# A change to a kernel

A Trainium2 kernel in raw Bass. Each change is traced through the code before it is run; then its result is given, and at the end why.

## The inputs

From the reference program:

~~~python
D_MODEL = 1024
BATCH = 1
SEQ = 512
DEPTH = 1
GRID_W = 64
CTX_LEN = 256
MIX_WIDTH = D_MODEL
RWKV_WIDTH = MIX_WIDTH // 2
HEAD_SIZE = 64
RWKV_HEADS = RWKV_WIDTH // HEAD_SIZE
FNET_WIDTH = MIX_WIDTH - RWKV_WIDTH
FNET_GROUPS = 8
FNET_GROUP_W = FNET_WIDTH // FNET_GROUPS
DECAY_LORA = 64
ICLR_LORA = 64
GATE_LORA = 128
N_DIR = 2
SHIFT_WIDTH = 3 * RWKV_WIDTH + N_DIR * (DECAY_LORA + ICLR_LORA + GATE_LORA)
IN_WIDTH = SHIFT_WIDTH + FNET_WIDTH
N_EXPERTS = 32
TOP_K = 4
D_FF = D_MODEL
SWIGLU_LIMIT = 7.0
SWIGLU_ALPHA = 1.702
EXPERT_BLOCK = 128
DEEPNORM_ALPHA = (2.0 * DEPTH) ** 0.25
DEEPNORM_BETA = (8.0 * DEPTH) ** -0.25
LN_EPS = 1e-5
GN_EPS = 64e-5
DEPTH_2 = 2
HEAD_DIM = 64
Q_BLOCK = 128
ROPE_THETA = 10000.0
EPS = 1e-6
NSA_HEADS = 8
NSA_KV_GROUPS = 2
NSA_CMP_LEN = 32
NSA_CMP_STRIDE = 16
NSA_CMP_HIDDEN = 128
NSA_SEL_LEN = 64
NSA_SEL_TOPK = 16
NSA_WINDOW = 512
FORCE_SCORE = 1e9
NSA_WIDTH = NSA_HEADS * HEAD_DIM
NSA_KV_WIDTH = NSA_KV_GROUPS * HEAD_DIM
def setup_inputs(seed=0):
    out = dict(first_inputs(seed))
    for name, value in second_inputs(seed + 1).items():
        if name != "x":
            out[name + "_2"] = value
    return out
def setup_inputs(seed=0):
    import zlib
    import numpy as np
    out = dict(_drawn_inputs(seed))
    spreads = {}
    factors = {'c_ctx': 2.88,
     'b_ada': 3.591,
     'w2_decay': 8.0,
     'a0': 3.39,
     'a2_iclr': 3.948,
     'r_k': 7.457,
     'k_k': 5.135,
     'k_a': 5.708,
     'gn_g': 8.0,
     'gn_b': 8.0,
     'b_fno': 8.0,
     'b_router': 8.0,
     'b1': 8.0,
     'b2': 8.0,
     'norm_g_2': 3.075,
     'mem_norm_g_2': 8.0,
     'nsa_q_norm_2': 8.0,
     'nsa_k_norm_2': 8.0,
     'cmp_pe_k_2': 8.0,
     'cmp_pe_v_2': 4.24,
     'fox_q_norm_2': 8.0,
     'fox_k_norm_2': 8.0,
     'mem_q_norm_2': 8.0,
     'mem_k_norm_2': 8.0}
    for name, (base, spread) in spreads.items():
        noise = np.random.default_rng([zlib.crc32(name.encode()), seed]).standard_normal(out[name].shape)
        drawn = base * np.exp(spread * noise) if base else spread * noise
        out[name] = __import__('jax').numpy.asarray(drawn.astype(out[name].dtype))
    for name, factor in factors.items():
        out[name] = (out[name] * factor).astype(out[name].dtype)
    return out
~~~

## The kernel

This version passes the check below. Parts that the changes do not touch are left out, as marked.

~~~python
from contextlib import ExitStack, contextmanager
import numpy as np
import concourse.bass as bass
from concourse import mybir
F32 = mybir.dt.float32
F32R = mybir.dt.float32r
I32 = mybir.dt.int32
U32 = mybir.dt.uint32
ALU = mybir.AluOpType
ACT = mybir.ActivationFunctionType
AX_X = mybir.AxisListType.X
P = 128
D = 1024
KD = D // P
SEQ = 512
CTX = 256
TT = SEQ // P
ALLT = SEQ + CTX
TA = ALLT // P
# ... lines 20 to 22 left out
HS = 64
SHIFT = 2048
FN = 512
E = 32
TOPK = 4
CH = 64
NCH = ALLT // CH
LATCH = SEQ // CH
LN_EPS = 1e-5
GN_EPS = 64e-5
RMS_EPS = 1e-6
ALPHA = 2.0 ** 0.25
# ... lines 35 to 40 left out
ROW_PIECES = (((0, 512),), ((640, 768), (512, 640), (768, 896), (1024, 1152)), ((1816, 2328),), ((2328, 2840),), ((3872, 4384),),
              ((896, 1024), (1152, 1280), (1280, 1304), (3352, 3360)), ((2840, 3352),))
ROW_PLACE = ((0, 0), (0, 512), (0, 1024), (0, 1536), (0, 2048), (1, 0), (1, 288))
# ... lines 44 to 49 stand in the diff
    f = np.arange(P)[None, :]
    same = (p // CH) == (f // CH)
# ... lines 52 to 103 left out
        at, where, parts = 0, {}, []
# ... lines 105 to 122 left out
        sems = [keep.enter_context(nc.semaphore(n)) for n in names]
# ... lines 124 to 128 left out
def bc(ap, axis, n):
    ap = ap.unsqueeze(axis)
    shape = list(ap.shape)
    shape[axis] = n
    return ap.to_broadcast(shape)
# ... lines 134 to 150 left out
        def _(dve):
            for g in range(0, len(groups), 2):
                dve.wait_ge(turned, g + 1)
                dst, src = copies(dve, g)
                dve.tensor_copy(dst, src if dst.ndim == 2 else src.rearrange("p (a b) -> p a b", a=dst.shape[1])).then_inc(evac_v, 1)
        @block.scalar
        def _(act):
            for g in range(1, len(groups), 2):
                act.wait_ge(turned, g + 1)
                dst, src = copies(act, g)
                act.activation(dst, src if dst.ndim == 2 else src.rearrange("p (a b) -> p a b", a=dst.shape[1]), ACT.Copy).then_inc(evac_a, 1)
# ... lines 162 to 172 left out
        def _(act):
            for g in range(len(groups)):
                act.wait_ge(turned, g + 1)
                act.activation(hi[:, g, :], bank[g % 4][:, :], ACT.Copy).then_inc(hi_done, 1)
        @block.vector
        def _(dve):
            for g in range(len(groups)):
                dve.wait_ge(hi_done, g + 1)
                dve.tensor_tensor(lo[:, g, :], bank[g % 4][:, :], hi[:, g, :].bitcast(F32), ALU.subtract).then_inc(lo_done, 1)
def turn_apart(nc, bank, ident, groups):
    with stage(nc, "turned", "hi_done", "lo_done") as (block, turned, hi_done, lo_done):
# ... lines 184 to 187 left out
        def _(pe):
            for g, (srcs, _, _) in enumerate(groups):
# ... lines 190 to 193 left out
                last.then_inc(turned, 1)
        @block.scalar
        def _(act):
            for g, (_, hi, _) in enumerate(groups):
                act.wait_ge(turned, g + 1)
                act.activation(hi, shaped(g, hi), ACT.Copy).then_inc(hi_done, 1)
        @block.vector
        def _(dve):
# ... lines 202 to 229 stand in the diff
    nq = 12
    both = 4
    mod_names = [f"ada_in{i}" for i in range(nb)]
    with stage(nc, *mod_names, "tab_in", "mix_in", "x_in", "ln_in", "c_in", "bias_in", "sig_ready", "cleared", "wide_ready", "prod", "kept", "full",
               "full_out", "var_ready", "root_ready", "normed", "spilled", "mod_spilled", "dve_step") as sems:
        block, ada_in = sems[0], sems[1:1 + nb]
        (tab_in, mix_in, x_in, ln_in, c_in, bias_in, sig_ready, cleared, wide_ready, prod, kept, full, full_out, var_ready, root_ready, normed,
         spilled, mod_spilled, dve_step) = sems[1 + nb:]
# ... lines 238 to 304 left out
                dve.tensor_tensor(T["part"][:, n % 2, :], bank[n % 4][:, :], T["adab"][:, n * 512:(n + 1) * 512], ALU.add).then_inc(kept, 1)
# ... lines 306 to 311 left out
                done(dve.tensor_tensor(x[:, t, :], x[:, t, :], T["gain"][:, :], ALU.mult))
                dve.tensor_tensor(x[:, t, :], x[:, t, :], T["bias"][:, :], ALU.add).then_inc(normed, 1)
# ... lines 314 to 325 left out
        def _(pe):
            pe.wait_ge(wide_ready, 1)
            pe.wait_ge(mix_in, 16)
            def spread(n):
                pe.wait_ge(kept, n + 1)
                for i, (m, v) in enumerate(jobs):
                    if m == n:
                        if i >= 4:
                            pe.wait_ge(full_out, i - 3)
                        pe.matmul(bank[4 + i % 4][:, :], S(f"row{v}"), T["part"][:, n % 2, :], start=True, stop=True).then_inc(full, 1)
            for n in range(nq):
                pe.wait_ge(ada_in[n % nb], 16 * (n // nb + 1))
                if n >= 4:
                    pe.wait_ge(kept, n - 3)
                for k in range(KD):
                    j = k % 4
                    last = pe.matmul(bank[n % 4][32 * j:32 * j + 32, :], T["cpad"][:, k, :], ring[n % nb][:, k, :],
                                     start=(k < 4), stop=(k >= 4))
                last.then_inc(prod, 1)
# ... lines 345 to 357 stand in the diff
        for d in range(2):
            v = A[name][0, d] if name != "r_k" else A[name][0, d].rearrange("h n -> (h n)")
# ... lines 360 to 368 left out
def project_in(nc, A, bank, T, H, ring, whi, wlo, F, rows_out, cleared):
# ... lines 370 to 372 left out
    with stage(nc, *names, "mu_in", "mu_ready", "lat", "ctx", "padded", "kept", "dve_step", "padded_used", "shift_done", "squashed", "w_hi", "w_lo",
               "wf_zeroed", "tab_in", "par_in") as sems:
        block, w_in = sems[0], sems[1:1 + nb]
        mu_in, mu_ready, lat, ctx, padded, kept, dve_step, padded_used, shift_done, squashed, w_hi, w_lo, wf_zeroed, tab_in, par_in = sems[1 + nb:]
# ... lines 377 to 491 left out
def rwkv_prepare(nc, ps, T, W, c):
    S = T["s"]
# ... lines 494 to 499 left out
        def _(pool):
            pool.tensor_copy(W["w2"][:, :], T["w2"][:, bass.ts(c, P)]).then_inc(cur, 1)
            pool.tensor_copy(W["a2"][:, :], T["a2"][:, bass.ts(c, P)]).then_inc(cur, 1)
            pool.tensor_copy(par[:, :], T["par"][:, c, :]).then_inc(cur, 1)
            pool.tensor_copy(W["v"][:, :], T["mT"][:, c + 8, :]).then_inc(cur, 1)
            pool.wait_ge(cur, 4)
# ... lines 506 to 553 left out
            done(dve.tensor_scalar(W["kk"][:, :], k, par[:, 6:7], None, ALU.mult))
# ... lines 555 to 572 left out
            done(dve.tensor_tensor(W["kk"][:, :], W["kk"][:, :], W["t0"][:, :], ALU.mult))
# ... lines 574 to 578 left out
                dve.scalar_tensor_tensor(out=W["rk"][:, d, :], in0=kd[:, 0:SEQ], scalar=par[:, 4 + d:5 + d],
                                         in1=r[:, 0:SEQ], op0=ALU.mult, op1=ALU.mult).then_inc(rk_ready, 1)
                done(dve.tensor_tensor(a, a, W["kk"][:, :], ALU.mult))
# ... lines 582 to 586 left out
                done(dve.scalar_tensor_tensor(out=ar[:, :, 0, :], in0=tiles(W["kk"][:, :]), scalar=-1.0,
                                              in1=tiles(W["e1"][:, d, :]), op0=ALU.mult, op1=ALU.mult))
# ... lines 589 to 592 left out
    S = T["s"]
# ... lines 594 to 620 left out
        def _(pool):
            eye = bc(S("eye2"), 1, 8)
            for g in range(nq):
                pool.tensor_copy(xt[g].rearrange("p (u s) -> p u s", u=8), eye).then_inc(eyes, 1)
                pool.tensor_copy(x[g].rearrange("p (u s) -> p u s", u=8), eye).then_inc(eyes, 1)
# ... lines 626 to 910 left out
def rwkv_output(nc, ps, T, W, c):
    S = T["s"]
# ... lines 913 to 928 left out
        def _(act):
            act.wait_ge(var_in, 1)
            act.activation(W["var"][:, :], W["var"][:, :], ACT.Sqrt).then_inc(root, 1)
            act.wait_ge(turned, 1)
            act.activation(T["mixT"][:, c, :], ps[:, 2, :], ACT.Copy).then_inc(act_step, 1)
            act.wait_ge(act_step, 1)
# ... lines 935 to 958 left out
def fourier(nc, ps, T, B):
    F = T["b"]
    with stage(nc, "chan", "chan_out", "pos", "pos_out", "maps", "maps_out") as (block, chan, chan_out, pos, pos_out, maps, maps_out):
        @block.vector
        def _(dve):
            for j in range(4):
                dve.wait_ge(maps, j + 1)
                dve.tensor_scalar(T["mixT"][:, 4 + j, :], ps[:, 6 + j % 2, :], B["bf"][:, j:j + 1], None, ALU.add).then_inc(maps_out, 1)
# ... lines 967 to 992 left out
        def _(act):
            for i in range(2 * TT):
                act.wait_ge(chan, i + 1)
                act.activation(B["f12"][:, i % 2, i // 2, :], ps[:, i % 2, :], ACT.Copy).then_inc(chan_out, 1)
# ... lines 997 to 1056 stand in the diff
            done.n += TT
            dve.wait_ge(dve_step, done.n)
            dve.tensor_tensor(T["g4"][:, :, :], R["m8"][:, :, 0:TOPK], bc(R["m8"][:, :, 0], 2, TOPK), ALU.subtract).then_inc(top, 1)
            for tt in range(TT):
                dve.max_index(R["i8"][:, tt, :], R["m8"][:, tt, :], R["lg"][:, tt, :]).then_inc(dve_step, 1)
# ... lines 1062 to 1070 left out
            dve.tensor_reduce(R["sel"][:, :, :], by_expert, AX_X, ALU.add).then_inc(sel, 1)
            dve.wait_ge(e4, 1)
# ... lines 1073 to 1075 left out
            g4 = T["g4"][:, :, :].rearrange("p t k -> p (t k)")
            done(dve.tensor_tensor(R["part"][:, :, :], R["eq"][:, :, :], bc(g4, 2, E), ALU.mult))
# ... lines 1078 to 1085 stand in the diff
            done(dve.tensor_copy(R["nblki"][:, :], R["nblk"][:, :]))
            done(dve.tensor_tensor_scan(R["first"][:, :], S("ones")[:, 0:E], R["nblk"][:, :], 0.0, ALU.mult, ALU.add))
            done(dve.tensor_tensor(R["first"][:, :], R["first"][:, :], R["nblk"][:, :], ALU.subtract))
            def chosen(dst, per_token_expert):
                done(dve.tensor_tensor(part, eq, per_token_expert, ALU.mult))
                done(dve.tensor_reduce(dst, R["part"][:, :, :], AX_X, ALU.add))
# ... lines 1092 to 1098 left out
            done(dve.scalar_tensor_tensor(out=R["low"][:, :], in0=R["low"][:, :], scalar=-64.0, in1=R["rank"][:, :], op0=ALU.mult, op1=ALU.add))
            done(dve.tensor_tensor(R["who"][:, :, :], bc(S("iota")[:, 0:64], 1, JK), bc(R["low"][:, :], 2, 64), ALU.is_equal))
            who = R["who"][:, :, :].rearrange("p (t k) s -> p t (k s)", k=TOPK)
# ... lines 1102 to 1108 stand in the diff
    if s < 8:
        return w1[:, 2 * (s % 4):2 * (s % 4) + 2, (s // 4) * D:(s // 4 + 1) * D]
    return w2[:, 2 * (s - 8):2 * (s - 8) + 2, :]
def experts(nc, A, ps, T, R, M, raw_in, stored, cleared, gathered, rows_in, rows_out):
    S = T["s"]
    NP, NS, EU = 12, RING, RING // int(np.gcd(RING, 12))
    HT = 64
    TURNED, ROWS_T = 5, 3
    WIDE = (0, 1)
    OUT = 2
    with stage(nc, "used", "indexed", "picked", "bias_done", "turned", "x_out", "biased", "mixed", "sig", "acted", "at", "at_out",
               "y_out", "written") as (
            block, used, indexed, picked, bias_done, turned, x_out, biased, mixed, sig, acted, at, at_out, y_out, written):
        def counter(eng, name, first=0):
            r = eng.alloc_register(name)
            eng.reg_mov(r, first)
            return r, lambda top=MAXB - 1: eng.snap(r, min_val=first, max_val=top)
# ... lines 1126 to 1128 left out
        def _(sp):
            r, now = counter(sp, "sp_blocks")
            def reload(e, j, count):
                sp.reg_add(r, r, blocks_of(sp, e))
                w = now(MAXB)
                for s in range(count):
# ... lines 1135 to 1140 stand in the diff
                    reload(i * EU + j, j, NP)
            for e in range(whole * EU, E):
                left = E * NP - NS - NP * e
                if left > 0:
                    reload(e, e % EU, min(NP, left))
        @block.gpsimd
# ... lines 1147 to 1153 stand in the diff
                with pool.Fori(0, blocks_of(pool, e)) as _:
                    w = now()
                    pool.wait_ge(turned, w + 1)
                    pool.tensor_tensor(M["index"][:, :], R["list"][:, bass.ds(w, 1)], M["none"][:, :], ALU.add).then_inc(indexed, 1)
# ... lines 1158 to 1167 left out
        def _(pe):
# ... lines 1169 to 1173 left out
            def turn_rows(w):
# ... lines 1175 to 1177 left out
                for k in range(1, KD):
                    mm = pe.transpose(ps[:, TURNED, k * HT:(k + 1) * HT], M["xrow"][:, k * P:(k + 1) * P], eye)
                mm.then_inc(turned, 1)
            def expert(i, j):
                e = i * EU + j
                with pe.Fori(0, blocks_of(pe, e)) as _:
                    w = now()
                    def bias(p):
# ... lines 1186 to 1283 left out
                        dve.tensor_tensor(M["arow"][:, p, :], li, M["arow"][:, p, :], ALU.mult).then_inc(acted, 1)
# ... lines 1285 to 1287 left out
def combine(nc, A, ps, T, x, G, spill, rows, rows_out):
    S = T["s"]
# ... lines 1290 to 1292 left out
        def _(sp):
            sp.dma_start(G["b2"][:, :], A["b2"][0]).then_inc(b2_in, 16)
            sp.dma_start(G["gate"][:, :], spill[:, 7168:8192]).then_inc(par_in, 16)
            sp.dma_start(x[:, :, :], spill[:, 0:4096].rearrange("p (t d) -> p t d", t=TT)).then_inc(x_in, 16)
            sp.dma_start(G["gain"][:, :], A["ln2_g"][0].partition_broadcast(P)).then_inc(par_in, 16)
            sp.dma_start(G["bias"][:, :], A["ln2_b"][0].partition_broadcast(P)).then_inc(par_in, 16)
        @block.gpsimd
        def _(pool):
            for j in range(TT * TOPK):
                pool.indirect_dma_start(G["row"][:, j, :], None, rows_out, bass.IndirectOffsetOnAxis(ap=T["slot"][:, j:j + 1], axis=0)).then_inc(rows[j // TOPK], 16)
# ... lines 1303 to 1317 left out
        mv = G["stats"][:, 0:2 * TT].rearrange("p (t s) -> p t s", s=2)
        six = G["stats"][:, 16:16 + 12 * TT].rearrange("p (t h s) -> p t h s", h=2, s=6)
        @block.scalar
        def _(act):
            for t in range(TT):
                act.wait_ge(var_ready, t + 1)
                act.activation(mv[:, t, 1:2], mv[:, t, 1:2], ACT.Sqrt).then_inc(root_ready, 1)
# ... lines 1325 to 1333 left out
                done(dve.tensor_tensor(f, ps[:, 2 * t:2 * t + 2, :].rearrange("p a b -> p (a b)"), G["gate"][:, :], ALU.mult))
# ... lines 1335 to 1343 left out
                done(dve.tensor_tensor(x[:, t, :], x[:, t, :], G["gain"][:, :], ALU.mult))
                done(dve.tensor_tensor(x[:, t, :], x[:, t, :], G["bias"][:, :], ALU.add))
# ... lines 1346 to 1355 left out
        def _(act):
            for src, hi, _ in jobs:
                act.activation(hi, src, ACT.Copy).then_inc(hi_done, 1)
        @block.vector
        def _(dve):
            for i, (src, hi, lo) in enumerate(jobs):
                dve.wait_ge(hi_done, i + 1)
                dve.tensor_tensor(lo, src, hi.bitcast(F32), ALU.subtract).then_inc(lo_done, 1)
            dve.wait_ge(lo_done, len(jobs))
def split_jobs(src, hi, lo, n, step=2):
    return [(src[:, i:i + step, :], hi[:, i:i + step, :], lo[:, i:i + step, :]) for i in range(0, n, step)]
# ... lines 1367 to 1371 left out
    with stage(nc, *[f"raw_in{i}" for i in range(nr)], "hi_done", "lo_done", "used", "prod", "prod_out") as sems:
        block, raw_in, (hi_done, lo_done, used, prod, prod_out) = sems[0], sems[1:1 + nr], sems[1 + nr:]
        @block.sync
        def _(sp):
            for q in range(count):
                n, part = q // parts, q % parts
                if q >= nr:
                    sp.wait_ge(lo_done, q - nr + 1)
                sp.dma_start(raw[q % nr][:, :, 0:width(n)], w_piece(n)[:, step * part:step * part + step, :]).then_inc(raw_in[q % nr], 16)
# ... lines 1381 to 1434 left out
    normed = [(place[n][:, :, a:b].rearrange("p t (h s) -> p t h s", s=size), gains, size) for n, a, b, gains, size in (
        (0, 0, 512, [(0, 8, L["qg"][:, :])], HS), (1, 256, 512, [(0, 2, L["kg"][:, 1, :]), (2, 2, L["kg"][:, 2, :])], HS),
        (2, 0, 512, [(0, 8, L["fqg"][:, :])], HS), (3, 0, 512, [(0, 8, L["fkg"][:, :])], HS), (4, 0, 512, [(0, 4, L["mqg"][:, :])], P))]
    turned = [place[0].rearrange("p t (h s) -> p t h s", s=HS), place[1][:, :, 128:512].rearrange("p t (h s) -> p t h s", s=HS)]
    count = parts * len(pieces)
    landed = {q: 16 * sum(len(pieces[p // parts]) for p in range(q % nr, q + 1, nr)) for q in range(count)}
    with stage(nc, *[f"raw_in{i}" for i in range(nr)], "hi_done", "lo_done", "used", "prod", "prod_out", "sig", "silu_out", "mean_in", "root", "dve_step") as sems:
        block, raw_in, (hi_done, lo_done, used, prod, prod_out, sig, silu_out, mean_in, root, dve_step) = sems[0], sems[1:1 + nr], sems[1 + nr:]
# ... lines 1443 to 1588 left out
def rms_rows(nc, h, x, gain, tmp, ss, n, width=D):
# ... lines 1590 to 1611 left out
        def _(sp):
            for dst, src in loads:
                sp.dma_start(dst, src).then_inc(loaded, 16)
            if loads:
                sp.wait_ge(loaded, 16 * len(loads))
        at, spans = 0, []
        for src, dsts, gain, size in jobs:
# ... lines 1619 to 1642 left out
        def _(act):
            act.wait_ge(mean_in, 1)
            act.activation(r[0:jobs[0][0].shape[0], 0:at], r[0:jobs[0][0].shape[0], 0:at], ACT.Sqrt).then_inc(root, 1)
def rope(nc, T, views, tmp):
    S = T["s"]
# ... lines 1648 to 1668 left out
        S = T["s"]
# ... lines 1670 to 1715 left out
    S = T["s"]
# ... lines 1717 to 1756 left out
        def _(act):
            act.wait_ge(shifted, 1)
            act.activation(s3, s3, ACT.Exp).then_inc(expd, 1)
            act.wait_ge(pt, 1)
            act.activation(Z["cpT"][:, :, :], ps[:, 2:4, :], ACT.Copy).then_inc(pt_out, 1)
            act.wait_ge(pt_out, 1)
def attention(nc, ps, T, Z, units, outs, loads=()):
    S = T["s"]
# ... lines 1765 to 1768 left out
        def _(sp):
            for dst, src in loads:
                sp.dma_start(dst, src).then_inc(loaded, 16)
            if loads:
                sp.wait_ge(loaded, 16 * len(loads))
# ... lines 1774 to 1858 left out
                    done(dve.tensor_tensor(rs, rs, u["gate"], ALU.mult))
# ... lines 1860 to 1874 left out
    S = T["s"]
# ... lines 1876 to 1923 left out
    with stage(nc, *[f"raw_in{i}" for i in range(nr)], "hi_done", "lo_done", "used", "gates", "branch", "sg", "mul", "dve_step") as sems:
        block, raw_in, (hi_done, lo_done, used, gates, branch, sg, mul, dve_step) = sems[0], sems[1:1 + nr], sems[1 + nr:]
# ... lines 1926 to 2021 left out
        def _(dve):
            Chain(dve, dve_step)(dve.tensor_tensor(x, x, y, ALU.add))
def load_stage(nc, pairs):
    with stage(nc, "moved") as (block, moved):
        @block.sync
        def _(sp):
            for dst, src in pairs:
                sp.dma_start(dst, src).then_inc(moved, 16)
            sp.wait_ge(moved, 16 * len(pairs))
def split_ring(s, sb, tag, place, step, n):
    raw = [place[:, step * i:step * i + step, :] for i in range(12 // step)]
    hi = [sb(s, f"{tag}hi{i}", [P, step, 512], F32R) for i in range(n)]
    lo = [sb(s, f"{tag}lo{i}", [P, step, 512], F32R) for i in range(n)]
    return raw, hi, lo
def copy_evac(dst):
    def evac(act, n, m, psum):
        return act.activation(dst(n, m), psum, ACT.Copy)
    return evac
def tiles4(dst, src, cols, nt):
# ... lines 2041 to 2046 left out
def program(nc, A, out):
    spill = nc.dram_tensor("kept_rows", (P, 8192), F32).ap()
    rows_in = nc.dram_tensor("expert_in", (SEQ, D), F32).ap()
    rows_out = nc.dram_tensor("expert_out", (64 * MAXB, D), F32).ap()
    with ExitStack() as top:
        def sb(ctx, name, shape, dt=F32):
            return ctx.enter_context(nc.sbuf_tensor(name, shape, dt))
        top.enter_context(nc.allow_non_contiguous_dma(reason="vectors of a few thousand elements, channel by partition"))
        psum = top.enter_context(nc.psum_tensor("ps", [P, 8, 512], F32))
        ps = psum[:, :, :]
        bank = [psum[:, i, :] for i in range(8)]
        T = {}
# ... lines 2059 to 2063 left out
        cleared = top.enter_context(nc.semaphore("rows_cleared"))
        gathered = top.enter_context(nc.semaphore("rows_gathered"))
# ... lines 2066 to 2071 stand in the diff
            T["mixT"] = sb(mix, "mixT", [P, KD, SEQ])
            with ExitStack() as mt:
# ... lines 2074 to 2098 left out
                            T["part"] = sb(s, "part", [P, 2, 512])
                            T["gain"] = sb(s, "gain", [P, D])
                            T["bias"] = sb(s, "bias", [P, D])
                            T["stats"] = sb(s, "stats", [P, 96])
# ... lines 2103 to 2130 left out
                with ExitStack() as s:
# ... lines 2132 to 2136 left out
                    with nc.Fori(0, 4) as c:
# ... lines 2138 to 2157 left out
                        with ExitStack() as q:
                            for n, shape in {"mean": [P, 16], "var": [P, 16], "big": [P, 1024], "rw": [P, TT, P]}.items():
# ... lines 2160 to 2185 stand in the diff
            T["slot"] = sb(route, "row_slot", [P, TT * TOPK], U32)
            T["gT"] = sb(route, "gT", [E, SEQ])
            with ExitStack() as moe:
# ... lines 2189 to 2246 stand in the diff
                nc.all_engine_barrier()
            with ExitStack() as s:
                G = {n: sb(s, "c_" + n, shape) for n, shape in {"row": [P, TT * TOPK, D], "weight": [P, TT * TOPK, P], "gate": [P, D], "gain": [P, D], "bias": [P, D], "b2": [E, D],
# ... lines 2250 to 2255 left out
            def _(dve):
                dve.tensor_copy(T["mask"][:, 0, :], ident).then_inc(copied, 1)
                dve.tensor_copy(T["mask"][:, 1, :], T["s"]("causal")).then_inc(copied, 1)
                dve.tensor_copy(T["headrow"][:, :], T["s"]("headrow")).then_inc(copied, 1)
                dve.wait_ge(copied, 3)
# ... lines 2261 to 2266 left out
def layer(nc, A, ps, bank, T, x, l, sb):
    S = T["s"]
    ident = S("ident")
    with ExitStack() as lay:
# ... lines 2271 to 2274 left out
        hT = sb(lay, "hT3", [P, KD, SEQ])
# ... lines 2276 to 2295 left out
                def _(dve):
                    dve.tensor_scalar(L["qg"][:, :], L["qg"][:, :], HS ** -0.5, None, ALU.mult).then_inc(scaled, 1)
                    dve.tensor_scalar(L["fqg"][:, :], L["fqg"][:, :], HS ** -0.5, None, ALU.mult).then_inc(scaled, 1)
                    dve.tensor_scalar(L["mqg"][:, :], L["mqg"][:, :], P ** -0.5, None, ALU.mult).then_inc(scaled, 1)
                    dve.wait_ge(scaled, 3)
# ... lines 2301 to 2456 left out
~~~

## The check

Each version is built for the chip and then run in the instruction-level simulator with its race detector on. The run must end, and the outputs must be finite and agree with the reference within bounds. A version can fail by a data race, a semaphore race, a deadlock, NaN or inf, wrong values, a read of memory that it has not written, or a refusal by the build. The simulator fills memory that was never written with NaN and refuses most reads of bytes that still belong to an earlier tile. The race detector takes semaphore waits and drains, with what follows from them, as order. Queue order serves between TensorE's matmuls and transposes, except in the row-tile case below; on another engine it does not order a compute instruction's write after an earlier compute instruction's read, whatever the distance. It also counts as data races, when nothing orders them, two engines on one PSUM bank and 32-partition quadrant, reads included; two matmuls from different row tiles of one tiling mode into one bank and quadrant; and two Pool instructions in which different Q7 cores both read or both write the same 16 partitions, the cores being counted from each operand's start partition. A wait on an engine's compute instruction covers its earlier compute instructions. Most reads of SBUF or PSUM bytes last written under another tensor's name are refused, padding included.

## Change 1, to the kernel above

~~~diff
--- before.py
+++ after.py
@@ -44,6 +44,8 @@
 SILU_PIECES = ((1304, 1816), (3360, 3872), (4384, 4896))
 NCMP = 31
 RING = 16
+EARLY = 10
+RING_AT = 229344 - RING * 8192
 MAXB = 64
 def constants():
     p = np.arange(P)[:, None]
@@ -202,28 +204,6 @@
             for g, (_, hi, lo) in enumerate(groups):
                 dve.wait_ge(hi_done, g + 1)
                 dve.tensor_tensor(lo, shaped(g, lo), hi.bitcast(F32), ALU.subtract).then_inc(lo_done, 1)
-def layer_norm_stage(nc, x, n, gain, bias, stats, eps=LN_EPS):
-    mv = stats[:, 0:2 * n].rearrange("p (t s) -> p t s", s=2)
-    six = stats[:, 16:16 + 12 * n].rearrange("p (t h s) -> p t h s", h=2, s=6)
-    with stage(nc, "dve_step", "var_ready", "root_ready") as (block, dve_step, var_ready, root_ready):
-        @block.vector
-        def _(dve):
-            done = Chain(dve, dve_step)
-            for t in range(n):
-                for h in range(2):
-                    done(dve.bn_stats(six[:, t, h, :], x[:, t, h * 512:(h + 1) * 512]))
-                done(dve.bn_aggr(mv[:, t, :], six[:, t, :, :]))
-            dve.tensor_scalar(mv[:, :, 1], mv[:, :, 1], eps, None, ALU.add).then_inc(var_ready, 1)
-            dve.wait_ge(root_ready, 1)
-            done(dve.reciprocal(mv[:, :, 1], mv[:, :, 1]))
-            for t in range(n):
-                done(dve.tensor_scalar(x[:, t, :], x[:, t, :], mv[:, t, 0:1], mv[:, t, 1:2], ALU.subtract, ALU.mult))
-            done(dve.tensor_tensor(x[:, 0:n, :], x[:, 0:n, :], bc(gain, 1, n), ALU.mult))
-            done(dve.tensor_tensor(x[:, 0:n, :], x[:, 0:n, :], bc(bias, 1, n), ALU.add))
-        @block.scalar
-        def _(act):
-            act.wait_ge(var_ready, 1)
-            act.activation(mv[:, :, 1], mv[:, :, 1], ACT.Sqrt).then_inc(root_ready, 1)
 def front(nc, A, bank, T, ring, spill):
     S = T["s"]
     nb = len(ring)
@@ -345,13 +325,6 @@
                 if n >= 1:
                     spread(n - 1)
             spread(nq - 1)
-def modulate_stage(nc, dst, src, n, scale, shift):
-    with stage(nc, "dve_step") as (block, dve_step):
-        @block.vector
-        def _(dve):
-            done = Chain(dve, dve_step)
-            done(dve.tensor_tensor(dst, src, bc(scale, 1, n), ALU.mult))
-            done(dve.tensor_tensor(dst, dst, bc(shift, 1, n), ALU.add))
 def param_loads(A, T):
     loads = []
     for i, name in enumerate(("w0", "a0", "r_k")):
@@ -997,60 +970,186 @@
             for j in range(4):
                 act.wait_ge(pos, j + 1)
                 act.activation(B["spec"][:, j, :], ps[:, 4 + j % 2, :], ACT.Copy).then_inc(pos_out, 1)
-def residual_stage(nc, x, y, gate, n):
-    with stage(nc, "dve_step") as (block, dve_step):
+def mix_out(nc, A, ps, T, spill, H, K, N):
+    S = T["s"]
+    with stage(nc, "w_in0", "w_in1", "w_in2", "w_in3", "x_in", "gate_in", "mod_in", "row_hi", "row_lo", "hi_done", "lo_done", "prod", "dve_step", "pool_step") as sems:
+        block, w_in, (x_in, gate_in, mod_in, row_hi, row_lo, hi_done, lo_done, prod, dve_step, pool_step) = sems[0], sems[1:5], sems[5:]
+        w = A["w_out"][0].rearrange("(k p) n -> p k n", p=P)
+        x = N["x1"]
+        six = N["stats"][:, 16:16 + 12 * TT].rearrange("p (t h s) -> p t h s", h=2, s=6)
+        @block.sync
+        def _(sp):
+            for q in range(4):
+                n, part = q // 2, q % 2
+                sp.dma_start(K["raw"][q][:, :, :], w[:, 4 * part:4 * part + 4, n * 512:(n + 1) * 512]).then_inc(w_in[q], 16)
+            sp.dma_start(N["g1"][:, :], spill[:, 4096:5120]).then_inc(gate_in, 16)
+            sp.dma_start(x[:, :, :], spill[:, 0:4096].rearrange("p (t d) -> p t d", t=TT)).then_inc(x_in, 16)
+            sp.dma_start(N["gain"][:, :], A["ln1_g"].partition_broadcast(P)).then_inc(mod_in, 16)
+            sp.dma_start(N["bias"][:, :], A["ln1_b"].partition_broadcast(P)).then_inc(mod_in, 16)
+            sp.dma_start(N["shift"][:, :], spill[:, 5120:6144]).then_inc(mod_in, 16)
+            sp.dma_start(N["scale"][:, :], spill[:, 6144:7168]).then_inc(mod_in, 16)
+        @block.gpsimd
+        def _(pool):
+            done = Chain(pool, pool_step)
+            pool.wait_ge(mod_in, 64)
+            done(pool.tensor_tensor(N["both"][:, :], N["bias"][:, :], N["scale"][:, :], ALU.mult))
+            done(pool.tensor_tensor(N["shift"][:, :], N["shift"][:, :], N["both"][:, :], ALU.add))
+            done(pool.tensor_tensor(N["scale"][:, :], N["scale"][:, :], N["gain"][:, :], ALU.mult))
+        @block.tensor
+        def _(pe):
+            pe.wait_ge(row_lo, 4)
+            for q in range(4):
+                n, part = q // 2, q % 2
+                pe.wait_ge(lo_done, q + 1)
+                for m in range(TT):
+                    o, at = ps[:, 4 * n + m, :], slice(m * P, (m + 1) * P)
+                    for k in range(4):
+                        kk = 4 * part + k
+                        w_hi, w_lo = K["hi"][q][:, k, :], K["lo"][q][:, k, :]
+                        pe.matmul(o, H["hi"][:, kk, at], w_hi, start=(kk == 0), stop=False)
+                        pe.matmul(o, H["hi"][:, kk, at], w_lo, start=False, stop=False)
+                        mm = pe.matmul(o, H["lo"][:, kk, at], w_hi, start=False, stop=(kk == KD - 1))
+                    if part == 1:
+                        mm.then_inc(prod, 1)
+        @block.scalar
+        def _(act):
+            for j in range(4):
+                act.activation(H["hi"][:, 2 * j:2 * j + 2, :], T["mixT"][:, 2 * j:2 * j + 2, :], ACT.Copy).then_inc(row_hi, 1)
+            for q in range(4):
+                act.wait_ge(w_in[q], 16)
+                act.activation(K["hi"][q][:, :, :], K["raw"][q][:, :, :], ACT.Copy).then_inc(hi_done, 1)
         @block.vector
         def _(dve):
             done = Chain(dve, dve_step)
-            done(dve.tensor_tensor(y, y, bc(gate, 1, n), ALU.mult))
-            done(dve.scalar_tensor_tensor(out=x, in0=x, scalar=ALPHA, in1=y, op0=ALU.mult, op1=ALU.add))
-def router(nc, A, ps, T, R):
+            for j in range(4):
+                at = slice(2 * j, 2 * j + 2)
+                dve.wait_ge(row_hi, j + 1)
+                dve.tensor_tensor(H["lo"][:, at, :], T["mixT"][:, at, :], H["hi"][:, at, :].bitcast(F32), ALU.subtract).then_inc(row_lo, 1)
+            for q in range(4):
+                dve.wait_ge(hi_done, q + 1)
+                dve.tensor_tensor(K["lo"][q][:, :, :], K["raw"][q][:, :, :], K["hi"][q][:, :, :].bitcast(F32), ALU.subtract).then_inc(lo_done, 1)
+            dve.wait_ge(gate_in, 16)
+            dve.wait_ge(x_in, 16)
+            for n in range(2):
+                cut = slice(n * 512, (n + 1) * 512)
+                for m in range(TT):
+                    dve.wait_ge(prod, TT * n + m + 1)
+                    done(dve.tensor_tensor(N["gated"][:, m % 2, :], ps[:, 4 * n + m, :], N["g1"][:, cut], ALU.mult))
+                    done(dve.scalar_tensor_tensor(out=x[:, m, cut], in0=x[:, m, cut], scalar=ALPHA, in1=N["gated"][:, m % 2, :], op0=ALU.mult, op1=ALU.add))
+                    done(dve.bn_stats(six[:, m, n, :], x[:, m, cut]))
+def settle(nc, A, ps, T, R, M, N, spill, rows_in, raw_in, stored):
     S = T["s"]
     JK = TT * TOPK
-    with stage(nc, "in_", "logit", "logit_out", "top", "e4", "sel", "gated", "rank", "gt_turned", "gt_out", "listed", "list_prod", "dve_step") as (
-            block, in_, logit, logit_out, top, e4, sel, gated, rank, gt_turned, gt_out, listed, list_prod, dve_step):
+    x, h = N["x1"], N["hrow"]
+    mv = N["stats"][:, 0:2 * TT].rearrange("p (t s) -> p t s", s=2)
+    six = N["stats"][:, 16:16 + 12 * TT].rearrange("p (t h s) -> p t h s", h=2, s=6)
+    with stage(nc, "b_in", "var_ready", "root_ready", "scaled", "normed", "taken", "h_ready", "kept", "saved", "turned", "ht_out", "high", "pool_step",
+               "in_", "logit", "logit_out", "top", "e4", "sel", "gated", "rank", "gt_turned", "gt_out", "listed", "list_prod", "dve_step") as (
+            block, b_in, var_ready, root_ready, scaled, normed, taken, h_ready, kept, saved, turned, ht_out, high, pool_step,
+            in_, logit, logit_out, top, e4, sel, gated, rank, gt_turned, gt_out, listed, list_prod, dve_step):
         @block.sync
         def _(sp):
             sp.dma_start(R["wr"][:, :, :], A["w_router"][0].rearrange("(k p) e -> p k e", p=P)).then_inc(in_, 16)
             sp.dma_start(R["br"][:, :], A["b_router"]).then_inc(in_, 16)
+            b1 = A["b1"][0].rearrange("e (p h n) -> h e p n", p=2, h=2)
+            for i in range(4):
+                sp.dma_start(N["b1r"][E * i:E * i + E, :].rearrange("e (p n) -> e p n", p=2), b1[i // 2]).then_inc(b_in, 16)
+            for g in range(EARLY):
+                sp.dma_start(M["raw"][:, g, :, :], piece_source(A, g // 12, g % 12)).then_inc(raw_in[g], 16)
+            for t in range(TT):
+                sp.wait_ge(kept, t + 1)
+                sp.dma_start(spill[:, t * D:(t + 1) * D], x[:, t, :]).then_inc(saved, 16)
+            sp.wait_ge(saved, 16 * TT)
+        @block.gpsimd
+        def _(pool):
+            done = Chain(pool, pool_step)
+            pool.memset(M["none"][:, :], 0)
+            done(pool.memset(M["yrow"][:, :], 0.0))
+            for t in range(TT):
+                pool.wait_ge(taken, t + 1)
+                done(pool.tensor_tensor(x[:, t, :], x[:, t, :], N["gain"][:, :], ALU.mult))
+                pool.tensor_tensor(x[:, t, :], x[:, t, :], N["bias"][:, :], ALU.add).then_inc(kept, 1)
+            pool.wait_ge(high, 1)
+            for i in (1, 3):
+                lo = slice(E * i, E * i + E)
+                done(pool.tensor_tensor(M["b12"][lo, :], N["b1r"][lo, :], M["b12"][lo, :].bitcast(F32), ALU.subtract))
         @block.tensor
         def _(pe):
+            def turn_rows(t):
+                pe.wait_ge(h_ready, t + 1)
+                if t >= 2:
+                    pe.wait_ge(ht_out, t - 1)
+                for k in range(KD):
+                    mm = pe.transpose(ps[:, 2 * (t % 2) + k // 4, (k % 4) * P:(k % 4) * P + P], h[:, t, k * P:(k + 1) * P], S("ident"))
+                mm.then_inc(turned, 1)
+            def logits(t):
+                pe.wait_ge(ht_out, t + 1)
+                o = ps[:, 4, t * E:(t + 1) * E]
+                for k in range(KD):
+                    pe.matmul(o, N["hT"][:, k, t * P:(t + 1) * P], R["wr"][:, k, :], start=(k == 0), stop=False)
+                return pe.matmul(o, T["onerow"][:, :], R["br"][:, :], start=False, stop=True)
+            turn_rows(0)
+            turn_rows(1)
             pe.wait_ge(in_, 32)
+            logits(0)
+            turn_rows(2)
+            logits(1)
+            turn_rows(3)
+            logits(2)
+            logits(3).then_inc(logit, 1)
+            pe.wait_ge(sel, 1)
+            every = R["sel"][:, :, :].rearrange("p t e -> p (t e)")
+            pe.matmul(ps[:, 5, 0:TT * E], S("before"), every, start=True, stop=False)
+            for t2 in range(TT - 1):
+                later = TT - 1 - t2
+                pe.matmul(ps[:, 5, (t2 + 1) * E:TT * E].rearrange("p (t e) -> p t e", e=E), S("ones"), bc(R["sel"][:, t2, :], 1, later),
+                          start=False, stop=(t2 == TT - 2))
             for tt in range(TT):
-                o = ps[:, 0, tt * E:(tt + 1) * E]
-                for k in range(KD):
-                    pe.matmul(o, T["hT"][:, k, tt * P:(tt + 1) * P], R["wr"][:, k, :], start=(k == 0), stop=False)
-                last = pe.matmul(o, T["onerow"][:, :], R["br"][:, :], start=False, stop=True)
-            last.then_inc(logit, 1)
-            pe.wait_ge(sel, 1)
-            for tt in range(TT):
-                o = ps[:, 1, tt * E:(tt + 1) * E]
-                for t2 in range(tt):
-                    pe.matmul(o, S("ones"), R["sel"][:, t2, :], start=(t2 == 0), stop=False)
-                pe.matmul(o, S("before"), R["sel"][:, tt, :], start=(tt == 0), stop=True)
-            for tt in range(TT):
-                last = pe.matmul(ps[:, 1, P:P + E], S("ones"), R["sel"][:, tt, :], start=(tt == 0), stop=(tt == TT - 1))
+                last = pe.matmul(ps[:, 5, P:P + E], S("ones"), R["sel"][:, tt, :], start=(tt == 0), stop=(tt == TT - 1))
             last.then_inc(rank, 1)
             pe.wait_ge(gated, 1)
             for tt in range(TT):
-                last = pe.transpose(ps[0:E, 2, tt * P:(tt + 1) * P], R["gates"][:, tt, :], S("ident"))
+                last = pe.transpose(ps[0:E, 6, tt * P:(tt + 1) * P], R["gates"][:, tt, :], S("ident"))
             last.then_inc(gt_turned, 1)
             pe.wait_ge(listed, 1)
             for j in range(JK):
-                last = pe.matmul(ps[0:64, 3, 0:MAXB], R["who"][:, j, :], R["where"][:, j, :], start=(j == 0), stop=(j == JK - 1))
+                last = pe.matmul(ps[0:64, 7, 0:MAXB], R["who"][:, j, :], R["where"][:, j, :], start=(j == 0), stop=(j == JK - 1))
             last.then_inc(list_prod, 1)
         @block.scalar
         def _(act):
+            act.wait_ge(var_ready, 1)
+            act.activation(mv[:, :, 1], mv[:, :, 1], ACT.Sqrt).then_inc(root_ready, 1)
+            act.wait_ge(scaled, 1)
+            for t in range(TT):
+                act.activation(x[:, t, :], x[:, t, :], ACT.Identity, scale=mv[:, t, 1:2], bias=N["minus"][:, t:t + 1]).then_inc(normed, 1)
+            for t in range(TT):
+                act.wait_ge(turned, t + 1)
+                act.activation(N["hT"][:, :, t * P:(t + 1) * P], ps[:, 2 * (t % 2):2 * (t % 2) + 2, :].rearrange("p b (k s) -> p (b k) s", s=P),
+                               ACT.Copy).then_inc(ht_out, 1)
+                act.dma_start(rows_in[t * P:(t + 1) * P, :], h[:, t, :]).then_inc(stored, 16)
+            act.wait_ge(b_in, 64)
+            act.activation(M["b12"][:, :], N["b1r"][:, :], ACT.Copy).then_inc(high, 1)
             act.wait_ge(logit, 1)
-            act.activation(R["lg"][:, :, :], ps[:, 0, 0:TT * E].rearrange("p (t e) -> p t e", e=E), ACT.Copy).then_inc(logit_out, 1)
+            act.activation(R["lg"][:, :, :], ps[:, 4, 0:TT * E].rearrange("p (t e) -> p t e", e=E), ACT.Copy).then_inc(logit_out, 1)
             act.wait_ge(top, 1)
             act.activation(T["g4"][:, :, :], T["g4"][:, :, :], ACT.Exp).then_inc(e4, 1)
             act.wait_ge(gt_turned, 1)
-            act.activation(T["gT"][:, :], ps[0:E, 2, :], ACT.Copy).then_inc(gt_out, 1)
+            act.activation(T["gT"][:, :], ps[0:E, 6, :], ACT.Copy).then_inc(gt_out, 1)
             act.wait_ge(gt_out, 1)
         @block.vector
         def _(dve):
             done = Chain(dve, dve_step)
+            for t in range(TT):
+                done(dve.bn_aggr(mv[:, t, :], six[:, t, :, :]))
+            dve.tensor_scalar(mv[:, :, 1], mv[:, :, 1], LN_EPS, None, ALU.add).then_inc(var_ready, 1)
+            dve.wait_ge(root_ready, 1)
+            done(dve.reciprocal(mv[:, :, 1], mv[:, :, 1]))
+            dve.scalar_tensor_tensor(out=N["minus"][:, :], in0=mv[:, :, 0], scalar=-1.0, in1=mv[:, :, 1], op0=ALU.mult, op1=ALU.mult).then_inc(scaled, 1)
+            for t in range(TT):
+                dve.wait_ge(normed, t + 1)
+                dve.tensor_tensor(h[:, t, :], x[:, t, :], N["scale"][:, :], ALU.mult).then_inc(taken, 1)
+                dve.wait_ge(taken, t + 1)
+                dve.tensor_tensor(h[:, t, :], h[:, t, :], N["shift"][:, :], ALU.add).then_inc(h_ready, 1)
             dve.wait_ge(logit_out, 1)
             for tt in range(TT):
                 dve.max(R["m8"][:, tt, :], R["lg"][:, tt, :]).then_inc(dve_step, 1)
@@ -1078,8 +1177,8 @@
             dve.tensor_reduce(R["gates"][:, :, :], part_by, AX_X, ALU.add).then_inc(gated, 1)
             dve.wait_ge(gated, 1)
             dve.wait_ge(rank, 1)
-            rk = ps[:, 1, 0:TT * E].rearrange("p (t e) -> p t e", e=E)
-            cnt = ps[:, 1, P:P + E]
+            rk = ps[:, 5, 0:TT * E].rearrange("p (t e) -> p t e", e=E)
+            cnt = ps[:, 5, P:P + E]
             done(dve.tensor_tensor(R["over"][:, :, :], bc(cnt, 2, 8), bc(S("edges"), 1, E), ALU.is_gt))
             done(dve.tensor_reduce(R["nblk"][:, :], R["over"][:, :, :], AX_X, ALU.add))
             done(dve.tensor_scalar(R["nblk"][:, :], R["nblk"][:, :], 1.0, None, ALU.add))
@@ -1102,7 +1201,7 @@
             done(dve.tensor_tensor(who, who, bc(S("token"), 2, TOPK * 64), ALU.mult))
             dve.tensor_tensor(R["where"][:, :, :], bc(S("iota")[:, 0:MAXB], 1, JK), bc(R["blk"][:, :], 2, MAXB), ALU.is_equal).then_inc(listed, 1)
             dve.wait_ge(list_prod, 1)
-            done(dve.tensor_copy(R["list"][:, :], ps[0:64, 3, 0:MAXB]))
+            done(dve.tensor_copy(R["list"][:, :], ps[0:64, 7, 0:MAXB]))
 def piece_source(A, e, s):
     w1 = A["w1"][0, e].rearrange("(k p) n -> p k n", p=P)
     w2 = A["w2"][0, e].rearrange("(k p) n -> p k n", p=P)
@@ -1135,6 +1234,8 @@
                     slot, ahead = (NP * j + s) % NS, NS + s
                     sp.wait_ge(used, w * NP + s + 1)
                     sp.dma_start(M["raw"][:, slot, :, :], piece_source(A, e + ahead // NP, ahead % NP)).then_inc(raw_in[slot], 16)
+            for g in range(EARLY, NS):
+                sp.dma_start(M["raw"][:, g, :, :], piece_source(A, g // NP, g % NP)).then_inc(raw_in[g], 16)
             whole = (E * NP - NS) // NP // EU
             with sp.Fori(0, whole) as i:
                 for j in range(EU):
@@ -1147,7 +1248,7 @@
         def _(pool):
             r, now = counter(pool, "pool_blocks")
             def gather(w):
-                pool.wait_ge(stored, 16)
+                pool.wait_ge(stored, 16 * TT)
                 pool.wait_ge(indexed, w + 1)
                 pool.indirect_dma_start(M["xrow"][:, :], None, rows_in, bass.IndirectOffsetOnAxis(ap=M["index"][:, :], axis=0)).then_inc(gathered, 16)
             with pool.Fori(0, E) as e:
@@ -2066,6 +2167,11 @@
         rows = [top.enter_context(nc.semaphore(f"rows_back{i}")) for i in range(TT)]
         T["onerow"] = sb(top, "onerow", [1, P])
         ident = T["s"]("ident")
+        N = {"stats": sb(top, "stats1", [P, 96]), "minus": sb(top, "minus1", [P, TT])}
+        at = RING_AT + EARLY * 8192
+        for n, shape in {"x1": [P, TT, D], "hT": [P, KD, SEQ], "gain": [P, D], "bias": [P, D], "scale": [P, D], "shift": [P, D]}.items():
+            N[n] = nc.alloc_sbuf_tensor_at("mid_" + n, shape, F32, offset=at)
+            at += 4 * int(np.prod(shape[1:]))
         with ExitStack() as mix:
             T["mixing"] = sb(mix, "mixing", [P, SMALL.shape[1] - COMMON])
             mix_at = nc.sbuf_base
@@ -2160,26 +2266,14 @@
                                 W[n] = sb(q, "out_" + n, shape)
                             rwkv_output(nc, ps, T, W, c)
             with ExitStack() as s:
-                mo = sb(s, "mo", [P, TT, D])
-                with ExitStack() as g:
-                    mh, ml = sb(g, "mixh", [P, KD, SEQ], F32R), sb(g, "mixl", [P, KD, SEQ], F32R)
-                    split_stage(nc, split_jobs(T["mixT"], mh, ml, KD))
-                    w = A["w_out"][0].rearrange("(k p) n -> p k n", p=P)
-                    split_gemm(nc, ps, lambda n: w[:, :, n * 512:(n + 1) * 512], lambda n: 512, 2, TT,
-                               lambda k, m: mh[:, k, m * P:(m + 1) * P], lambda k, m: ml[:, k, m * P:(m + 1) * P],
-                               *split_ring(g, sb, "o", sb(g, "oraw", [P, 12, 512]), 4, 2),
-                               copy_evac(lambda n, m: mo[:, m, n * 512:(n + 1) * 512]))
-                x1 = sb(s, "x1", [P, TT, D])
-                g1 = sb(s, "g1", [P, D])
-                gain = sb(s, "gain1", [P, D])
-                bias = sb(s, "bias1", [P, D])
-                stats = sb(s, "stats1", [P, 96])
-                load_stage(nc, [(x1[:, :, :], spill[:, 0:4096].rearrange("p (t d) -> p t d", t=TT)),
-                                (g1[:, :], spill[:, 4096:5120]),
-                                (gain[:, :], A["ln1_g"][0].partition_broadcast(P)), (bias[:, :], A["ln1_b"][0].partition_broadcast(P))])
-                residual_stage(nc, x1[:, :, :], mo[:, :, :], g1[:, :], TT)
-                layer_norm_stage(nc, x1[:, :, :], TT, gain[:, :], bias[:, :], stats)
-                load_stage(nc, [(spill[:, 0:4096].rearrange("p (t d) -> p t d", t=TT), x1[:, :, :])])
+                H = {n: sb(s, "mix_" + n, [P, KD, SEQ], F32R) for n in ("hi", "lo")}
+                raw_at = nc.sbuf_base
+                K = {"raw": [sb(s, f"o_raw{i}", [P, 4, 512]) for i in range(4)],
+                     "lo": [nc.alloc_sbuf_tensor_at(f"o_lo{i}", [P, 4, 512], F32R, offset=raw_at + 8192 * i) for i in range(4)],
+                     "hi": [sb(s, f"o_hi{i}", [P, 4, 512], F32R) for i in range(4)]}
+                for n, shape in {"g1": [P, D], "both": [P, D], "gated": [P, 2, 512]}.items():
+                    N[n] = sb(s, "mo_" + n, shape)
+                mix_out(nc, A, ps, T, spill, H, K, N)
         x = sb(top, "x", [P, TT, D])
         with ExitStack() as route:
             T["g4"] = sb(route, "g4", [P, TT, TOPK])
@@ -2189,58 +2283,23 @@
                 raw_in = [moe.enter_context(nc.semaphore(f"raw_in{i}")) for i in range(RING)]
                 stored = moe.enter_context(nc.semaphore("rows_stored"))
                 R = {"nblki": sb(moe, "nblki", [P, E], I32), "list": sb(moe, "list", [64, MAXB], U32)}
-                M = {"raw": sb(moe, "raw", [P, RING, 2, D]), "b12": sb(moe, "ex_b12", [P, D], F32R)}
+                M = {"raw": nc.alloc_sbuf_tensor_at("raw", [P, RING, 2, D], F32, offset=RING_AT), "b12": sb(moe, "ex_b12", [P, D], F32R),
+                     "none": sb(moe, "ex_none", [64, 1], U32), "yrow": sb(moe, "ex_yrow", [P, 512])}
                 with ExitStack() as s:
-                    hrow = x
-                    mod = sb(s, "mod2", [P, 2 * D])
-                    b1r = sb(s, "b1r", [P, D])
-                    with stage(nc, "moved") as (block, moved):
-                        @block.sync
-                        def _(sp):
-                            b1 = A["b1"][0].rearrange("e (p h n) -> h e p n", p=2, h=2)
-                            sp.dma_start(mod[:, :], spill[:, 5120:7168]).then_inc(moved, 16)
-                            sp.dma_start(hrow[:, :, :], spill[:, 0:4096].rearrange("p (t d) -> p t d", t=TT)).then_inc(moved, 16)
-                            for i in range(4):
-                                sp.dma_start(b1r[E * i:E * i + E, :].rearrange("e (p n) -> e p n", p=2), b1[i // 2]).then_inc(moved, 16)
-                            sp.wait_ge(moved, 16 * 6)
-                            for g in range(RING):
-                                sp.dma_start(M["raw"][:, g, :, :], piece_source(A, g // 12, g % 12)).then_inc(raw_in[g], 16)
-                    modulate_stage(nc, hrow[:, :, :], hrow[:, :, :], TT, mod[:, D:2 * D], mod[:, 0:D])
-                    with stage(nc, "high", "low_") as (block, high, low_):
-                        @block.scalar
-                        def _(act):
-                            act.dma_start(rows_in.rearrange("(t p) d -> p t d", p=P), hrow[:, :, :]).then_inc(stored, 16)
-                            act.activation(M["b12"][:, :], b1r[:, :], ACT.Copy).then_inc(high, 1)
-                            act.wait_ge(high, 1)
-                        @block.vector
-                        def _(dve):
-                            dve.wait_ge(high, 1)
-                            for i in (1, 3):
-                                lo = slice(E * i, E * i + E)
-                                dve.tensor_tensor(M["b12"][lo, :], b1r[lo, :], M["b12"][lo, :].bitcast(F32), ALU.subtract).then_inc(low_, 1)
-                            dve.wait_ge(low_, 2)
-                    hT = sb(s, "hT2", [P, KD, SEQ])
-                    T["hT"] = hT
-                    turn(nc, bank, ident, tiles4(T["hT"], lambda t, c: hrow[:, t, c * P:(c + 1) * P], KD, TT))
+                    N["hrow"] = x
+                    N["b1r"] = sb(s, "b1r", [P, D])
                     for n, shape in {"wr": [P, KD, E], "br": [1, E], "lg": [P, TT, E], "m8": [P, TT, 8], "i4f": [P, TT, TOPK], "sum4": [P, TT],
                                      "sel": [P, TT, E], "gates": [P, TT, E], "eq": [P, TT * TOPK, E], "part": [P, TT * TOPK, E],
                                      "where": [P, TT * TOPK, MAXB], "first": [P, E], "row": [P, TT * TOPK], "rank": [P, TT * TOPK], "blk": [P, TT * TOPK], "low": [P, TT * TOPK], "over": [P, E, 8], "nblk": [P, E],
                                      "who": [P, TT * TOPK, 64]}.items():
                         R[n] = sb(s, "rt_" + n, shape)
                     R["i8"] = sb(s, "rt_i8", [P, TT, 8], U32)
-                    router(nc, A, ps, T, R)
+                    settle(nc, A, ps, T, R, M, N, spill, rows_in, raw_in, stored)
                 with ExitStack() as s:
-                    for n, shape in {"arow": [P, 2, 256], "gl": [P, 2, 2, 256], "xrow": [64, D], "xT": [P, KD, 64], "aT": [P, KD, 64], "yrow": [P, 512]}.items():
+                    for n, shape in {"arow": [P, 2, 256], "gl": [P, 2, 2, 256], "xrow": [64, D], "xT": [P, KD, 64], "aT": [P, KD, 64]}.items():
                         M[n] = sb(s, "ex_" + n, shape)
                     M["pick"] = sb(s, "ex_pick", [P, P], F32R)
                     M["index"] = sb(s, "ex_index", [64, 1], U32)
-                    M["none"] = sb(s, "ex_none", [64, 1], U32)
-                    with stage(nc, "zero") as (block, zero):
-                        @block.vector
-                        def _(dve):
-                            dve.memset(M["none"][:, :], 0).then_inc(zero, 1)
-                            dve.memset(M["yrow"][:, :], 0.0).then_inc(zero, 1)
-                            dve.wait_ge(zero, 2)
                     experts(nc, A, ps, T, R, M, raw_in, stored, cleared, gathered, rows_in, rows_out)
                 for sem in raw_in + [stored, cleared]:
                     nc.sync.sem_clear(sem)
~~~

### Trace

1. Hunks in order.
- Adds `EARLY = 10` and `RING_AT = 229344 - RING * 8192`.
- Removes `layer_norm_stage` with its `var_ready` and `root_ready` waits.
- Removes `modulate_stage`.
- `residual_stage` becomes `mix_out` (banks 0-7, `K` raw/hi/lo, `N`). `router` becomes `settle` (transposes in banks 0-3, router in 4-7, new Pool block).
- `rk` and `cnt` move to bank 5.
- The `list` copy reads bank 7.
- `experts` SP loads ring slots 10..15.
- `gather` waits `stored >= 64`.
- `stats1` and `minus1` join `top`; six `mid_` tensors get fixed offsets.
- The `mix_out` call; `o_lo{i}` aliases `o_raw{i}`.
- `raw` is placed at `RING_AT`; `none` and `yrow` are allocated earlier; three small stages go.

2. Space. `RING_AT` = 229344 − 131072 = 98272. The `mid_` tensors start at 98272 + 81920 = 180192 and take 16384 + 16384 + 4·4096 = 49152 bytes. They end at 229344, below 224 KiB = 229376, and cover exactly slots 10..15. `mix_out` stacks `mixT` 16384, `H` 32768, raw 32768, hi 32768 and 12288 of small tiles, 126976 in all, under 180192 before `top` and `mixing`. Those two sizes are left out, so no total can be formed, and the same holds for the stack below 98272 in `settle`.

3. `mix_out` split. Does `lo[q]`, written over `raw[q]`, overtake the ACT read of `raw[q]`? `dve.wait_ge(hi_done, q + 1)` precedes the write, for q=0 at 1 and q=3 at 4. After that instruction nothing reads `raw[q]`. PE reads `lo[q]` under its own name behind `pe.wait_ge(lo_done, q + 1)`, and `H` behind `row_lo >= 4`. Each weight DMA owns its `w_in[q]`.

4. `mix_out` PSUM. q=0 opens banks 0..3 with `start=(kk == 0)`. q=1 (kk 4..7) closes them and raises `prod` to 1..4. q=2 and q=3 do the same in banks 4..7, `prod` 5..8. DVE at n=0, m=0 waits `prod >= 1` and reads bank 0 while PE is in bank 1 or later. At n=1, m=3 it waits 8 and reads bank 7. No bank is reused, and `gated[m % 2]` is protected by `done` on every step, provided `Chain` increments and waits as its uses suggest; its body is left out.

5. Modulation values. The old `mod` was `spill[:, 5120:7168]`, shift first and scale second, and the new loads match. Pool forms shift + bias·scale, then scale·gain, behind `mod_in >= 64`, the full count of four DMAs. So h = x̂·gain·scale + bias·scale + shift, the same expression as before. `A["ln1_g"].partition_broadcast(P)` drops the `[0]`; how the builder shapes that is not printed and stays open.

6. `settle` normalisation. `bn_aggr` → `var_ready` → Sqrt → `root_ready` → reciprocal → `scaled` → ACT rewrites `x[:, t]` → `normed`. DVE reads `x[:, t]` after `normed >= t+1` and raises `taken`. Pool overwrites `x[:, t]` only after `pool.wait_ge(taken, t + 1)`, and SP spills it after `kept >= t+1`. `sp.wait_ge(saved, 16 * TT)` is 64, all four DMAs. Each hand-off has its wait.

7. Transposes. t=0 uses banks 0,1; t=1 banks 2,3; t=2 banks 0,1 after `ht_out >= 1`; t=3 banks 2,3 after `ht_out >= 2`. ACT reads each pair after `turned >= t+1`. `logits(t)` waits `ht_out >= t+1` and writes bank 4, which ACT reads only after `logit`. Is there a cycle? `logits(0)` needs `turned` 1, already issued; `logits(3)` needs `turned` 4, issued before it. The `rows_in` DMA follows `turned >= t+1`, hence `h_ready`. Four stores give 64, matching `16 * TT`.

8. Bank 5. The first matmul covers columns 0:128 with `start=True`. The Trainium skill, "PSUM — Partial Sum Buffer", states that a starting matmul clears the written-bits of the bank and sets them on its own columns, and that later matmuls add where a bit is set. So t2=0 adds to 32:128, t2=1 to 64:128, t2=2 to 96:128: tile tt receives all earlier tiles. The count group at 128:160 clears bits but not data, after the rank group has ended. The ranks are unchanged.

9. Pool neighbours in `settle`. The last loop trip (t=3) issues the multiply under `done`, then `pool.tensor_tensor(x[:, t, :], x[:, t, :], N["bias"][:, :], ALU.add).then_inc(kept, 1)`. This add starts at partition 0 and spans 128, so cores 2 and 3 read and write partitions 32-47 and 48-63. The next Pool instruction (i=1) works on `lo = slice(32, 64)`. Counted from start partition 32, cores 0 and 1 read and write those same partitions.

10. Does anything order the two? Between them stands only `pool.wait_ge(high, 1)`. `high` follows ACT's waits on `b_in >= 64` and `turned >= 4`, which trace back through `h_ready` 4 and `taken` 4 to `normed`. `kept` is waited on by SP alone, and nothing flows from SP's later instructions to ACT or Pool in this stage. The `done` wait after the multiply covers earlier Pool instructions, not the add. The Trainium skill, "GPSIMD Engine Reference", warns that consecutive Pool instructions are no barrier between Q7 cores. The check counts two Pool instructions as racing when different cores both read or both write the same 16 partitions. Its wording names partitions, not bytes, and includes read against read. The tensors differ (`x1` against `b12` and `b1r`), yet the pair meets the stated rule with no order between them. The i=3 subtract (partitions 96-127) comes after the `done` on i=1, which covers the add, so only the first pair is exposed.

11. Remaining Pool points. The `none` memset (64 partitions) and the `yrow` memset both start at partition 0, so the cores agree, and the `done` on the second covers the first. The subtract writes a float32r `b12` from Pool, where DVE wrote it before; on that the Trainium skill does not say. Start partitions of its three operands are equal.

12. Ring. Slots 0..9 load in `settle`; slots 10..15 load at the head of `experts`, before the first `reload`. Each `raw_in[g]` still gets one first increment of 16. Those six loads overwrite the `mid_` tensors, whose readers are covered inside `settle` by `saved`, `logit`, `kept` and `h_ready`; the ordering at the stage boundary lies in `stage`, which is left out. Each slot is written under the name `raw` before it is read.

13. Weighing. Values, PSUM banks and semaphore counts close. Two build questions stay open (the broadcast without `[0]`, the float32r output on Pool), and neither is decided by printed lines. The unordered Pool pair of steps 9-10 is present on every schedule, since order comes only from waits and drains, with what follows from them. The forecast is a data race in `settle`, between the t=3 bias add and the `b12[32:64]` subtract.

Verdict before the run: it fails with a data race (chance of passing: 22 in 100).

### Result

The version failed with a data race.

~~~text
RaceCondition: Serialization hazard (Pool instruction with Q7 core 2 reading SBUF partitions 32-47 then Pool instruction with Q7 core 0 reading SBUF partitions 32-47): the earlier instruction is Pool instruction #58 and engine Pool is only synchronized with Pool instructions through #57 when the current instruction issues; two Q7 cores both reading, or both writing, the same 16 SBUF partitions at the same time can corrupt data and hang the Pool engine (seen on trn2 hardware). Make the Pool engine wait for the earlier instruction's completion before it issues the current one.
Earlier instruction:
I-4746 :  PL TensorTensor wait:S[pool_step]>=5 out=[dt.float32@mid_x1_49_set+3072:[[4096, 128], [1, 1024]]] in=[dt.float32@mid_x1_49_set+3072:[[4096, 128], [1, 1024]], dt.float32@mid_bias_52_set:[[1024, 128], [1, 1024]]] op=AluOpType.add  update:S[kept]++1
Current instruction:
I-4748 :  PL TensorTensor wait:S[high]>=1 out=[dt.float32r@ex_b12_set+32768:[[1024, 32], [1, 1024]]] in=[dt.float32@b1r_set+32768:[[1024, 32], [1, 1024]], dt.float32@ex_b12_set+32768:[[1024, 32], [1, 1024]]] op=AluOpType.subtract  update:S[pool_step]++1
~~~

## Trying a fix

Steps 9 and 10 found this fault. Instruction #58, I-4746, is the t=3 bias add; I-4748 is the `b12` subtract for i=1. Core 2 against core 0 on partitions 32-47 is that pair, unordered beyond #57. Pool must wait for its own fourth `kept`.

~~~diff
--- before.py
+++ after.py
@@ -1071,4 +1071,5 @@
                 pool.tensor_tensor(x[:, t, :], x[:, t, :], N["bias"][:, :], ALU.add).then_inc(kept, 1)
             pool.wait_ge(high, 1)
+            pool.wait_ge(kept, TT)
             for i in (1, 3):
                 lo = slice(E * i, E * i + E)
~~~

`kept` reaches 4 only when the t=3 add completes, so the i=1 subtract is ordered after it, and the i=3 subtract follows through `done`. All four increments precede the wait in Pool's program and need nothing from later Pool work, so no deadlock arises. No space or semaphore is added. The remaining risk is a second fault that the first one hid, in the ring handover, the mapped tiles or the numbers. Chance of passing: 82 in 100.

The patched version passed the check.

The run confirms that the pair is ordered and that the wait deadlocks nothing; the patched version was not run on a chip. The patch cures the fault. It gives up only the overlap of the i=1 subtract with the end of the last bias add, and the Pool work stays on Pool. Returning the two subtracts to DVE would be another place to mend, at the cost of that part of the change.

## Why change 1 failed

The rule comes from the check and the message: two Q7 cores may not both read, or both write, the same 16 partitions without a wait or an explicit drain, whatever the tensors. The message reports that this can corrupt data and hang the Pool engine, as seen on trn2 hardware. Before the change the subtracts and the bias addition ran on DVE, where the rule does not apply.

The trace in hindsight. Steps 9 and 10 decided it, and they hold. Steps 2, 4 and 12 rested on left-out lines (stack sizes, `Chain`, `stage`); the message's `pool_step>=5` fits the reading of `Chain`. The run reached the simulator, so the build accepted the broadcast without `[0]` and the float32r output on Pool, and the patched version keeps both, as it keeps the fixed offsets and the bank 5 accumulation. Step 11's claim that the two memsets need no wait between them is borne out under this check: the patched version has none there and passed.

To carry over. When an instruction moves to Pool, or a Pool operand starts at a partition other than that of an earlier Pool instruction's operand, count cores from each start partition. Where different cores both read, or both write, the same 16 partitions, check that a wait or a drain on Pool orders the later instruction after the earlier one's completion, directly or through what follows from it. A semaphore that only another engine awaits does not order them, unless Pool then waits on a signal that follows from that wait.
